# A change to a kernel

A Trainium2 kernel in raw Bass. Each change is traced through the code before it is run; then its result is given, and at the end why.

## The inputs

From the reference program:

~~~python
D_MODEL = 1024
BATCH = 1
SEQ = 512
DEPTH = 4
DEC_BATCH = 1
DEC_SEQ = 64
PAST_LEN = 256
CHUNK = 64
N_MIXERS = 3
N_SB = (DEPTH + 2) // 3
N_CONV = (DEPTH + 1) // 3
N_GLA = DEPTH // 3
SB_HEADS = 16
SB_HEAD_DIM = D_MODEL // SB_HEADS
SB_Q_BLOCK = 128
CONV_WIDTH = 3
GLA_HEADS = 4
GLA_KEY_DIM = D_MODEL // 2
GLA_VALUE_DIM = D_MODEL
GLA_DK = GLA_KEY_DIM // GLA_HEADS
GLA_DV = GLA_VALUE_DIM // GLA_HEADS
GLA_GATE_RANK = 16
GLA_GATE_NORMALIZER = 16.0
GLA_IN_DIM = 2 * GLA_KEY_DIM + 2 * GLA_VALUE_DIM + GLA_GATE_RANK
MLP_HIDDEN = 4 * D_MODEL
NORM_EPS = 1e-6
kernel_name = 'hybrid_stickbreak_shortconv_gla_stream_step'
_drawn_inputs = setup_inputs
def setup_inputs(seed: int = 0) -> dict:
    key = jax.random.key(seed)
    ks = jax.random.split(key, 24)
    f32 = jnp.float32
    def nrm(k, shape, scale=1.0):
        return jax.random.normal(k, shape, f32) * scale
    def w(k, shape, fan_in):
        return jax.random.normal(k, shape, f32) * (fan_in ** -0.5)
    def gain(k, shape):
        return 1.0 + 0.1 * jax.random.normal(k, shape, f32)
    return {
        'x_prompt': nrm(ks[0], (BATCH, SEQ, D_MODEL)),
        'x_sample': nrm(ks[1], (DEC_BATCH, DEC_SEQ, D_MODEL)),
        'cache_sb_k': nrm(ks[2], (N_SB, DEC_BATCH, PAST_LEN, SB_HEADS, SB_HEAD_DIM)),
        'cache_sb_v': nrm(ks[3], (N_SB, DEC_BATCH, PAST_LEN, SB_HEADS, SB_HEAD_DIM)),
        'state_conv': nrm(ks[4], (N_CONV, DEC_BATCH, CONV_WIDTH - 1, D_MODEL)),
        'state_gla': nrm(ks[5], (N_GLA, DEC_BATCH, GLA_HEADS, GLA_DK, GLA_DV), 0.5),
        'norm_mix': gain(ks[6], (DEPTH, D_MODEL)),
        'norm_mlp': gain(ks[7], (DEPTH, D_MODEL)),
        'sb_w_qkv': w(ks[8], (N_SB, D_MODEL, 3 * D_MODEL), D_MODEL),
        'sb_w_o': w(ks[9], (N_SB, D_MODEL, D_MODEL), D_MODEL),
        'conv_w_in': w(ks[10], (N_CONV, D_MODEL, 3 * D_MODEL), D_MODEL),
        'conv_w': w(ks[11], (N_CONV, CONV_WIDTH, D_MODEL), CONV_WIDTH),
        'conv_w_out': w(ks[12], (N_CONV, D_MODEL, D_MODEL), D_MODEL),
        'gla_w_in': w(ks[13], (N_GLA, D_MODEL, GLA_IN_DIM), D_MODEL),
        'gla_w_gk2': w(ks[14], (N_GLA, GLA_GATE_RANK, GLA_KEY_DIM), GLA_GATE_RANK),
        'gla_b_gk': nrm(ks[15], (N_GLA, GLA_KEY_DIM), 0.1),
        'gla_norm': gain(ks[16], (N_GLA, GLA_DV)),
        'gla_w_o': w(ks[17], (N_GLA, GLA_VALUE_DIM, D_MODEL), GLA_VALUE_DIM),
        'mlp_w_up': w(ks[18], (DEPTH, D_MODEL, MLP_HIDDEN), D_MODEL),
        'mlp_w_down': w(ks[19], (DEPTH, MLP_HIDDEN, D_MODEL), MLP_HIDDEN),
        'norm_final': gain(ks[20], (D_MODEL,)),
    }
def setup_inputs(seed=0):
    import zlib
    import numpy as np
    out = dict(_drawn_inputs(seed))
    spreads = {}
    factors = {}
    for name, (base, spread) in spreads.items():
        noise = np.random.default_rng([zlib.crc32(name.encode()), seed]).standard_normal(out[name].shape)
        drawn = base * np.exp(spread * noise) if base else spread * noise
        out[name] = __import__('jax').numpy.asarray(drawn.astype(out[name].dtype))
    for name, factor in factors.items():
        out[name] = (out[name] * factor).astype(out[name].dtype)
    return out
~~~

## The kernel

This version passes the check below. Parts that the changes do not touch are left out, as marked.

~~~python
from contextlib import ExitStack
import concourse.bass as bass
from concourse import mybir
F32 = mybir.dt.float32
F32R = mybir.dt.float32r
BF16 = mybir.dt.bfloat16
U8 = mybir.dt.uint8
ALU = mybir.AluOpType
ACT = mybir.ActivationFunctionType
P = 128
EPS = 1e-6
CLAMP = 2.0 ** 62
MASKED = -1e30
TRI = 8.0
D = 1024
KC = D // P
TP = 512
TS = 64
T = TP + TS
HALF = T // 2
NT = 5
SLAB = 256
HEADS = 16
HD = 64
# ... lines 25 to 30 left out
V_MIX, V_MLP, V_FIN, V_CONV, V_BG, V_GN, V_STATE, V_ROWS = 0, 32, 64, 72, 96, 100, 102, 118
# ... lines 32 to 38 left out
GH = 4
GDK, GDV = 128, 256
GT = GH * T
# ... lines 42 to 47 left out
def trunk(nc, x_prompt, x_sample, cache_sb_k, cache_sb_v, state_conv, state_gla, norm_mix, norm_mlp, sb_w_qkv, sb_w_o,
          conv_w_in, conv_w, conv_w_out, gla_w_in, gla_w_gk2, gla_b_gk, gla_norm, gla_w_o, mlp_w_up, mlp_w_down,
          norm_final, y_prompt, y_sample, sb_k_p, sb_v_p, sb_k_s, sb_v_s, conv_p, conv_s, gla_p, gla_s):
    with ExitStack() as ctx:
        def sb(name, shape, dt):
            return ctx.enter_context(nc.sbuf_tensor(name, shape, dt))
        def sem(name):
            return ctx.enter_context(nc.semaphore(name))
# ... lines 56 to 58 left out
        X = sb("X", [P, KC, T], F32)
# ... lines 60 to 63 left out
        ident = sb("ident", [P, P], F32)
        identb = sb("identb", [P, P], BF16)
        negones = sb("negones", [P, P], F32)
        tri = sb("tri", [P, P], F32)
        sums = sb("sums", [P, 2, P], F32R)
# ... lines 69 to 72 left out
        rank_raw = sb("rank_raw", [P, KC, 16], F32)
        dec = sb("dec", [P, GH, NT], F32)
        rt, rt_m, rt_l = (sb(n, [P, NT], F32) for n in ("rt", "rt_m", "rt_l"))
        e2 = sb("e2", [P, 2 * 580], F32)
        conv_y = sb("conv_y", [P, 578], F32)
# ... lines 78 to 83 left out
        mixs = passing("mixs", [P, 9216], F32)
        ahi = sb("ahi", [P, KC, T], F32R)
        alo = sb("alo", [P, KC, T], F32R)
        stg = passing("stg", [P, 9216], F32)
        rankw = passing("rankw", [P, 2, KC, P], F32R)
        hhi = sb("hhi", [P, KC, T], F32R)
        hlo = sb("hlo", [P, KC, T], F32R)
        duo = [ctx.enter_context(nc.psum_tensor(f"bank{i}", [P, D], F32)) for i in range(4)]
        bank = [duo[i // 2][:, 512 * (i % 2):512 * (i % 2) + 512] for i in range(8)]
# ... lines 93 to 97 left out
        slab_in = [sem("slab_in0"), sem("slab_in1")]
        w_hi = sem("w_hi")
        w_lo = sem("w_lo")
        chunk_done = sem("chunk_done")
        acc_free = sem("acc_free")
        sq_ready, ssq_add, xg_hi, xg_ready = sem("sq_ready"), sem("ssq_add"), sem("xg_hi"), sem("xg_ready")
        norm_sum, norm_v, norm_a = sem("norm_sum"), sem("norm_v"), sem("norm_a")
        hid_sq, hid_hi, hid_ready = sem("hid_sq"), sem("hid_hi"), sem("hid_ready")
        mix_hi, mix_ready = sem("mix_hi"), sem("mix_ready")
        x_in = [sem(f"x_in{i}") for i in range(NT)]
        vec_in, const_ready, pool_step = sem("vec_in"), sem("const_ready"), sem("pool_step")
        ident_ready, x_squared = sem("ident_ready"), sem("x_squared")
        tp_ready, ev_v, ev_a = sem("tp_ready"), sem("ev_v"), sem("ev_a")
        ck_in, cv_in = sem("ck_in"), sem("cv_in")
        z_ready, e_ready, l_ready, sp_ready = (sem(n) for n in ("z_ready", "e_ready", "l_ready", "sp_ready"))
        sp_hi, sp_lo, r_ready, a_ready, av_done = (sem(n) for n in ("sp_hi", "sp_lo", "r_ready", "a_ready", "av_done"))
        sbt_ready, sbt_v, sbt_a = sem("sbt_ready"), sem("sbt_v"), sem("sbt_a")
        u_ready, y_ready, g_ready, conv_pre = sem("u_ready"), sem("y_ready"), sem("g_ready"), sem("conv_pre")
        rank_in, wgk_in, gs_in = sem("rank_in"), sem("wgk_in"), sem("gs_in")
        rank_hi, rank_lo, rank_mm, gkl_ready, gk_mm, reset_ready = (sem(n) for n in
                                                                    ("rank_hi", "rank_lo", "rank_mm", "gkl_ready",
                                                                     "gk_mm", "reset_ready"))
        gate_n, gate_e, gate_c, gate_l, gate_m, gate_sum = (sem(n) for n in ("gate_n", "gate_e", "gate_c", "gate_l",
                                                                             "gate_m", "gate_sum"))
        og_e, og_c, og_l, og_m, og_s, og_g = (sem(n) for n in ("og_e", "og_c", "og_l", "og_m", "og_s", "og_g"))
        vt_tp, vt_v, vt_a = sem("vt_tp"), sem("vt_v"), sem("vt_a")
        kd_diff, kq_exp, qi_ready, kd_ready = (sem(n) for n in ("kd_diff", "kq_exp", "qi_ready",
# ... lines 125 to 132 stand in the diff
        y_ev, y_tp, y_raw, y_v, y_a, y_stored = (sem(n) for n in ("y_ev", "y_tp", "y_raw", "y_v", "y_a", "y_stored"))
        def cols(w):
            return w.rearrange("(k p) c -> p k c", p=P)
        mix_in = [cols(sb_w_qkv[0]), cols(conv_w_in[0]), cols(gla_w_in[0]), cols(sb_w_qkv[1])]
        mix_out = [cols(sb_w_o[0]), cols(conv_w_out[0]), cols(gla_w_o[0]), cols(sb_w_o[1])]
        def slabs(eng, count, body, peeled=0):
            for s in range(peeled):
# ... lines 140 to 144 left out
        CK = stg[:, 7168:9216].rearrange("p (j f) -> p j f", j=2)
        VT = mixs[:, 0:5120].rearrange("p (t f) -> p t f", t=NT)
        CV = mixs[:, 5120:7168].rearrange("p (j f) -> p j f", j=2)
        CKT = mixs[:, 7168:9216].rearrange("p (c k) -> p c k", c=KC)
        KT = flat(0, 8)[:, 0:4 * D].rearrange("p (t f) -> p t f", t=4)
        scr = flat(16, 24)
        def weighted(u):
            e = stg[:, (u + 1) * D:(u + 2) * D] if u < 3 else e2[:, 0:D] if u % 5 == 4 else scr[:, u % 5 * D:(u % 5 + 1) * D]
            return e.rearrange("p (e c) -> p e c", e=2)
        def parts(u):
            if u == UNITS - 1:
                both = split_q[:, 4 * T:8 * T]
            elif u % 4 == 3:
                both = split_r[:, 2 * D:4 * D]
            elif u % 4 == 2:
                both = hlo[:, :, :].rearrange("p c t -> p (c t)")[:, 2560:4608] if u < 12 else split_q[:, 0:4 * T]
            else:
                hi, lo = (w[:, 1].rearrange("p k c -> p (k c)")[:, u % 4 * D:(u % 4 + 1) * D] for w in (whi, wlo))
                return [v.rearrange("p (e c) -> p e c", e=2) for v in (hi, lo)]
            return [both[:, i * D:(i + 1) * D].rearrange("p (e c) -> p e c", e=2) for i in range(2)]
# ... lines 165 to 169 left out
        U = [e2[:, 580 * i:580 * i + 580] for i in range(2)]
        prompt, sample = slice(0, TP), slice(TP, T)
        def heads(t):
            return t.rearrange("p (h t) -> p h t", h=GH)
        def states(t):
            return t.rearrange("p (h e) -> p h e", h=GH)
        SS, SP_ = states(mixs[:, 5120:6144]), [states(mixs[:, 6144 + D * i:7168 + D * i]) for i in range(2)]
        Cs = stg[:, 0:GT]
        att = stg[:, GT:GT + 2048].rearrange("p (h t) -> p h t", h=GH)
# ... lines 179 to 191 stand in the diff
            if s == 4:
                return [(m, h) for h in range(GH + 1)]
            return [(s - 3, h) for h in ((0, 1), (2, 3, 4))[m] if h < GH or LEVELS[s - 3] != 64] if 5 <= s <= 10 else []
        def group(li, h):
            return 5 * li + h
        LEVEL_GROUPS = 5 * len(LEVELS) - 1
        G = big[:, 16:24, :]
# ... lines 199 to 201 left out
        def prompt_halves(t, h):
            v = t[:, h * T:h * T + TP].rearrange("p (b s) -> p b s", s=P)
            return v[:, :, 0:P // 2], v[:, :, P // 2:P]
        def peel(count, norm, last):
            return count if last or norm == 4 else 2 if norm is not None else 0
# ... lines 207 to 213 left out
        def _(sp):
            for t in range(NT):
                src = x_prompt[0, t * P:(t + 1) * P, :] if t < 4 else x_sample[0]
                n = P if t < 4 else TS
                sp.dma_start(flat(0, 9)[0:n, t * D:(t + 1) * D], src).then_inc(x_in[t], 16)
# ... lines 219 to 242 left out
            for t in range(NT):
                dst, n = (y_prompt[0, t * P:(t + 1) * P, :], P) if t < 4 else (y_sample[0], TS)
# ... lines 245 to 251 left out
        def _(pe):
# ... lines 253 to 431 left out
            def linear_hooks(s, m):
# ... lines 433 to 455 left out
                elif s >= 4:
                    for li, h in level_groups(s, m):
# ... lines 458 to 461 left out
                        elif li and h == 0:
                            pe.wait_ge(lv_q, li)
                            pe.wait_ge(lv_k, li)
# ... lines 465 to 468 left out
                        for i in range(4):
                            at_, w = (h * T + i * P, P) if h < GH else (i * T + TP, TS)
# ... lines 471 to 474 left out
                            mm = pe.matmul(b[0:P if h < GH else TS, i * w:(i + 1) * w], ks[:, at_:at_ + (P if h < GH else TS)],
                                           q, start=True, stop=True)
                        mm.then_inc(gl_mm, 1)
            def linear_attention(layer):
                base = first_slab(layer)
                def reuse(n):
                    if n >= 8:
                        pe.wait_ge(vt_a if n % 2 else vt_v, (n - 8) // 2 + 1)
                    return bank[(4 + n) % 8]
                pe.wait_ge(gl_cp, LEVEL_GROUPS)
                for n in range(10):
# ... lines 486 to 489 left out
                    for c in range(4):
                        mm = pe.transpose(b[0:w, c * P:(c + 1) * P], big[:, 8 + 4 * g + c, t * P:t * P + w], ident[:])
                    mm.then_inc(vt_tp, 1)
                pe.wait_ge(kd_ready, 1)
                for t in range(NT):
                    w, b = P if t < 4 else TS, reuse(10 + t)
# ... lines 496 to 543 stand in the diff
                return pe.transpose(bk[0:w, i:i + P], big[:, c, t * P:t * P + w], ident[:])
            def y_transposes(s, m):
                if (s, m) == (2, 0):
                    pe.wait_ge(y_ev, 4)
                    for t in range(4):
                        for c in range(4):
                            mm = y_chunk(t, c, bank[4 + t])
# ... lines 551 to 562 left out
            def tails_out_(s, m):
                if (s, m) == (0, 0):
                    pe.wait_ge(tails_ready, KC)
                    pe.transpose(bank[4][0:4 * KC, 0:P], tails[:].rearrange("p j i c -> p (j i c)"), ident[:]).then_inc(tails_tp, 1)
# ... lines 567 to 591 left out
            pe.wait_ge(ssq_add, 9 * 8 + KC)
            row_sums(ssq, True)
            pe.wait_ge(sq_ready, 8 * 8 + KC)
# ... lines 595 to 599 left out
        def _(act):
# ... lines 601 to 644 left out
            def token_squares(t):
                n = P if t < 4 else TS
                act.wait_ge(x_in[t], 16)
                act.activation(stg[0:n, 0:D], flat(0, 9)[0:n, t * D:(t + 1) * D], ACT.Square,
                               accum_out=x_sq[0:n, t:t + 1]).then_inc(x_squared, 1)
# ... lines 650 to 670 left out
            def keys_out(sb_index):
                def between(s, m):
                    for n in KEYS_AT[2 * s + m]:
                        if n % 2:
                            t, g = n // 2, n % 2
                            w = P if t < 4 else TS
                            dst = KT[:, t, g * 512:(g + 1) * 512] if t < 4 else e2[0:TS, g * 512:(g + 1) * 512]
# ... lines 678 to 727 left out
            def convolution(s, m):
                if s % 3 == 2:
                    c = 2 * (s // 3) + m
                    act.wait_ge(g_ready, c + 1)
                    act.activation(hhi[:, c, :], big[:, c, :], ACT.Copy).then_inc(mix_hi, 1)
            def decays(li):
                act.wait_ge(lv_l, li)
                act.wait_ge(lv_r, li)
# ... lines 736 to 738 left out
                act.activation(d, d, ACT.Exp, scale=1 / 16).then_inc(lv_e, 1)
            def linear_hooks(s, m):
                def gate_exp(r):
                    act.wait_ge(gate_n, r + 1)
                    act.activation(dt3[:, 2 * r:2 * r + 2, :], Cs3[:, 2 * r:2 * r + 2, :], ACT.Exp).then_inc(gate_e, 1)
                def gate_ln(r):
                    act.wait_ge(gate_c, r + 1)
                    d = dt3[:, 2 * r:2 * r + 2, :]
                    act.activation(d, d, ACT.Ln, bias=1.0).then_inc(gate_l, 1)
# ... lines 748 to 755 left out
                if s == 10 and m == 0:
                    act.wait_ge(gl_mm, group(7, 0))
                    act.activation(LV[0], Cs, ACT.Exp, scale=-1 / 16).then_inc(kq_exp, 1)
                    ends = Cs3[:, :, 0:TP].rearrange("p h (t s) -> p h t s", t=4)[:, :, :, P - 1]
                    act.activation(dec[:, :, 0:4], ends, ACT.Exp, scale=-1 / 16).then_inc(kq_exp, 1)
                    act.activation(dec[:, :, 4:5], Cs3[:, :, T - 1:T], ACT.Exp, scale=-1 / 16).then_inc(kq_exp, 1)
                if s == 11 and m == 0:
                    act.wait_ge(kd_diff, 1)
                    act.activation(LV[1], LV[1], ACT.Exp, scale=1 / 16).then_inc(kq_exp, 1)
                if 6 <= s <= 9 and m == 0:
                    r = s - 6
                    act.wait_ge(og_m, r + 1)
                    act.activation(sig[r % 2], sig[r % 2], ACT.Exp, scale=-1.0).then_inc(og_s, 1)
                if 5 <= s <= 8:
                    r = s - 5
                    if m == 0:
                        if r >= 2:
                            act.wait_ge(og_g, 2 * (r - 1))
                        act.wait_ge(acc_free, 2 * (first_slab(2) + s) + 4)
                        act.activation(sig[r % 2], G[:, 2 * r:2 * r + 2, :], ACT.Exp, scale=-1.0).then_inc(og_e, 1)
                    else:
                        act.wait_ge(og_c, r + 1)
                        act.activation(sig[r % 2], sig[r % 2], ACT.Ln, bias=1.0).then_inc(og_l, 1)
# ... lines 779 to 816 stand in the diff
                    w = P if t < 4 else TS
                    act.wait_ge(y_tp, t + 1)
                    act.activation(VT[0:w, t, 0:512], bank[4 + t % 4][0:w, :], ACT.Copy).then_inc(y_raw, 1)
            for layer in range(4):
                base = first_slab(layer)
                run(base, IN_SLABS, nothing, norm=2 * layer,
                    between=convolution if layer == 1 else linear_hooks if layer == 2 else None)
# ... lines 824 to 827 left out
                def residual(b, i, gain):
                    def epilogue(s, m):
                        act.wait_ge(ssq_add, 9 * i + 2 * s + m + 1)
                        act.wait_ge(acc_free, 2 * (b + s) + m + 5)
                        if gain is not None:
# ... lines 833 to 835 left out
                def hidden(b, g):
                    def epilogue(s, m):
                        act.wait_ge(acc_free, 2 * (b + s) + m + 5)
                        c = 2 * s + m
                        act.activation(sq_h[m], relu_t[m], ACT.Square).then_inc(hid_sq, 1)
                        act.activation(at(hhi, c), relu_t[m], ACT.Square).then_inc(hid_hi, 1)
# ... lines 842 to 856 left out
            act.activation(rt_l[:], rt_m[:], ACT.Ln).then_inc(norm_a, 1)
            act.wait_ge(norm_a, 2 * 8 + 1)
            act.activation(rt[:], rt_l[:], ACT.Exp, scale=-0.5).then_inc(norm_a, 1)
            act.wait_ge(norm_v, 5 * 8 + 5)
            for t in range(NT):
                w, bk = (P, bank[4 + t]) if t < 4 else (TS, bank[0])
                act.wait_ge(y_tp, NT + t + 1)
                act.activation(VT[0:w, t, 512:1024], bk[0:w, :], ACT.Copy, scale=rt[0:w, t:t + 1]).then_inc(y_a, 1)
        @block.vector
        def _(dve):
            dve.sem_inc(w_lo, 2)
            dve.sem_inc(acc_free, 4)
            def split(n, u):
                dve.wait_ge(w_hi, n + 1)
                dve.tensor_tensor(wlo[:, u], raw[:, u], whi[:, u].bitcast(F32), ALU.subtract).then_inc(w_lo, 1)
# ... lines 872 to 900 left out
            def inverse_root(i):
                dve.wait_ge(norm_sum, i + 1)
                for h in range(2):
                    ins = dve.tensor_scalar(ms[:, h * HALF:(h + 1) * HALF], bank[6 + h][:, 0:HALF], -1 / (TRI * D), EPS,
# ... lines 905 to 918 left out
            def project_out(layer):
                def epilogue(s, u, m):
                    if layer == 1 and isinstance(s, int) and (s, m) == (0, 0):
                        dve.wait_ge(kv_stored, 16 * 4)
                    for h in range(2):
                        hs = slice(h * HALF, (h + 1) * HALF)
                        dst, acc = part(big, in_chunk(layer, s, m), hs), bank[2 * m + h][:, 0:HALF]
                        if layer in (0, 3) and 2 * s + m < 8:
                            ins = dve.scalar_tensor_tensor(dst, acc, HD ** -0.5, rstd[:, hs], ALU.mult, ALU.mult)
                        elif layer == 2 and 2 * s + m < GH:
                            ins = dve.scalar_tensor_tensor(dst, acc, float(GDK) ** -0.5, rstd[:, hs], ALU.mult, ALU.mult)
                        else:
                            ins = dve.tensor_tensor(dst, acc, rstd[:, hs], ALU.mult)
# ... lines 932 to 940 left out
            def keys_out(sb_index):
                def between(s, m):
                    for n in KEYS_AT[2 * s + m]:
                        if n % 2 == 0:
                            t, g = n // 2, n % 2
                            w = P if t < 4 else TS
                            dst = KT[:, t, g * 512:(g + 1) * 512] if t < 4 else e2[0:TS, g * 512:(g + 1) * 512]
# ... lines 948 to 1011 left out
            def lo_part(layer, c, src):
                dve.wait_ge(mix_hi, 8 * layer + c + 1)
                dve.tensor_tensor(hlo[:, c, :], src, hhi[:, c, :].bitcast(F32), ALU.subtract).then_inc(mix_ready, 1)
            def right_exponents(li):
# ... lines 1016 to 1018 left out
                if half == 64:
                    for h in range(GH):
                        (cl, cr), (_, dr) = prompt_halves(Cs, h), prompt_halves(d, h)
                        ins = dve.tensor_tensor(dr, cl[:, :, 63:64].to_broadcast([P, 4, 64]), cr, ALU.subtract)
                else:
                    (cl, cr), (_, dr) = halves(Cs, half), halves(d, half)
                    mid = cl[:, :, half - 1:half].to_broadcast([P, GT // (2 * half), half])
                    ins = dve.tensor_tensor(dr, mid, cr, ALU.subtract)
                ins.then_inc(lv_r, 1)
            def decayed_queries(li):
                half, d = LEVELS[li], LV[li % 2]
                dve.wait_ge(lv_e, li)
                if half == 64:
                    for h in range(GH):
                        dr, qr = prompt_halves(d, h)[1], prompt_halves(Q, h)[1]
                        ins = dve.tensor_tensor(dr, qr, dr, ALU.mult)
                else:
                    dr, qr = halves(d, half)[1], halves(Q, half)[1]
                    ins = dve.tensor_tensor(dr, qr, dr, ALU.mult)
                ins.then_inc(lv_q, 1)
            def merge_group(li, h):
                half, n = LEVELS[li], group(li, h)
                rows, w = (P, P) if h < GH else (TS, TS)
                a, b = att[:, h, :] if h < GH else ats[:, :, :].rearrange("p h t -> p (h t)"), bank[4 + n % 4]
                dve.wait_ge(gl_mm, n + 1)
                if half == 0:
                    m = ident[0:rows, 0:w].unsqueeze(1).to_broadcast([rows, 4, w])
                    dve.tensor_tensor(a.rearrange("p (t s) -> p t s", t=4), b[0:rows, 0:4 * w].rearrange("p (t s) -> p t s", t=4),
                                      m, ALU.mult).then_inc(gl_cp, 1)
                else:
                    a = a.rearrange("p (t b s) -> p t b s", t=4, s=2 * half)[:, :, :, half:2 * half]
                    src = b[0:rows, 0:2 * w].rearrange("p (t b s) -> p t b s", t=4, s=half)
                    m = lmask[0:rows, li, 0:w // 2].rearrange("p (b s) -> p b s", s=half).unsqueeze(1)
                    dve.wait_ge(gl_cp, n)
                    dve.copy_predicated(a, m.to_broadcast([rows, 4, w // (2 * half), half]), src).then_inc(gl_cp, 1)
            def linear_hooks(s, m):
# ... lines 1055 to 1058 left out
                def gate_scan(r):
# ... lines 1060 to 1065 left out
                    for c in (2 * r, 2 * r + 1):
                        dve.tensor_tensor_scan(Cs3[:, c, :], reset, dt3[:, c, :], 0.0, ALU.mult,
                                               ALU.add).then_inc(gate_sum, 1)
                if (s, m) == (0, 1):
                    dve.wait_ge(rank_hi, 1)
                    dve.tensor_tensor(rankw[:, 1, :, 0:16], rank_raw[:], rankw[:, 0, :, 0:16].bitcast(F32),
                                      ALU.subtract).then_inc(rank_lo, 1)
                if (s, m) == (1, 1):
                    dve.wait_ge(rank_mm, 1)
                    for h in range(2):
                        hs = slice(h * HALF, (h + 1) * HALF)
                        ins = dve.tensor_tensor(gkl[:, hs], bank[6 + h][0:16, 0:HALF], rstd[0:16, hs], ALU.mult)
                    ins.then_inc(gkl_ready, 1)
                if s == 2:
                    dve.wait_ge(gk_mm, m + 1)
                    for i in range(2):
                        c = 2 * m + i
                        for h in range(2):
                            ins = dve.tensor_scalar(Cs3[:, c, h * HALF:(h + 1) * HALF], bank[4 + 2 * i + h][:, 0:HALF], -1.0,
                                                    vec[:, V_BG + c:V_BG + c + 1], ALU.mult, ALU.subtract)
                    ins.then_inc(gate_n, 1)
                if (s, m) in ((2, 1), (3, 0)):
                    gate_clamp(s - 2)
                if s == 3:
                    gate_scan(m)
# ... lines 1091 to 1105 stand in the diff
                    for i in range(2):
                        c = 2 * r + i
                        dve.scalar_tensor_tensor(G[:, c, :], G[:, c, :], vec[:, V_GN + c % 2:V_GN + c % 2 + 1],
                                                 sig[r % 2][:, i, :], ALU.mult, ALU.mult).then_inc(og_g, 1)
                if 5 <= s <= 8:
                    r = s - 5
                    if m == 0:
                        dve.wait_ge(og_e, r + 1)
                        dve.tensor_scalar(sig[r % 2], sig[r % 2], CLAMP, None, ALU.min).then_inc(og_c, 1)
                    else:
                        dve.wait_ge(og_l, r + 1)
                        dve.scalar_tensor_tensor(sig[r % 2], G[:, 2 * r:2 * r + 2, :], -1.0, sig[r % 2], ALU.mult,
                                                 ALU.max).then_inc(og_m, 1)
                if (s, m) == (10, 1):
                    dve.wait_ge(kq_exp, 1)
                    dve.wait_ge(lv_q, 7)
                    dve.tensor_tensor(Q, Q, LV[0], ALU.mult).then_inc(qi_ready, 1)
                if (s, m) == (11, 0):
                    dve.wait_ge(kq_exp, 4)
# ... lines 1125 to 1139 stand in the diff
                        dve.wait_ge(o_mm, t)
                    if t:
                        dve.wait_ge(s_new, 4 * t)
                    for h in range(GH):
                        src = bank[4 + h // 2][:, (h % 2) * GDV:(h % 2 + 1) * GDV]
                        if t == 0:
                            dve.tensor_copy(SP_[0][:, h, :], src).then_inc(s_new, 1)
                        else:
# ... lines 1148 to 1180 stand in the diff
                    dve.tensor_copy(tails_t[:], bank[4][0:4 * KC, 0:P]).then_inc(tails_out, 1)
            for layer in range(4):
                base = first_slab(layer)
                run(base, IN_SLABS, project_out(layer), norm=2 * layer,
                    between=convolution if layer == 1 else linear_hooks if layer == 2 else None, unrolled=layer in (0, 3))
                if layer in (0, 3):
                    stick_breaking(layer, layer // 3)
                elif layer == 2:
                    linear_attention(layer)
                def residual(b, i, gain):
                    def epilogue(s, u, m):
# ... lines 1192 to 1194 left out
                        for h in range(2):
                            hs = slice(h * HALF, (h + 1) * HALF)
                            ins = dve.tensor_tensor(part(X, j, hs), bank[2 * m + h][:, 0:HALF], part(X, j, hs),
                                                    ALU.add)
                        ins.then_inc(acc_free, 1)
# ... lines 1200 to 1203 left out
                        elif gain is not None:
                            normed(i, j, gain)
                    return epilogue
                def hidden(b, g):
                    def epilogue(s, u, m):
                        c = 2 * s + m
                        n = 8 * (GROUPS * layer + g)
                        for h in range(2):
                            hs = slice(h * HALF, (h + 1) * HALF)
                            ins = dve.scalar_tensor_tensor(relu_t[m][:, hs], bank[2 * m + h][:, 0:HALF], 0.0, rstd[:, hs],
                                                           ALU.max, ALU.mult)
                        ins.then_inc(acc_free, 1)
                        dve.wait_ge(hid_hi, n + c + 1)
                        dve.tensor_tensor(at(hlo, c), sq_h[m], at(hhi, c).bitcast(F32),
                                          ALU.subtract).then_inc(hid_ready, 1)
# ... lines 1219 to 1233 left out
            dve.tensor_scalar(rt_m[0:TS, 4:5], bank[1][0:TS, 4:5], -1 / (TRI * D), EPS, ALU.mult,
                              ALU.add).then_inc(norm_v, 1)
# ... lines 1236 to 1244 left out
        def _(pool):
# ... lines 1246 to 1320 left out
            def convolution(layer):
                state = vec[:, V_STATE:V_STATE + 16].rearrange("p (i c) -> p c i", i=2)
# ... lines 1323 to 1339 left out
            def tails_stored():
                pool.wait_ge(tails_out, 1)
                for i in range(2):
                    for j, dst in ((0, conv_p), (1, conv_s)):
                        row = (2 * j + i) * KC
                        pool.dma_start(dst[0, 0, i].rearrange("(c p) -> c p", p=P), tails_t[row:row + KC, :]).then_inc(stored, 16)
            def linear_attention(layer):
                base = first_slab(layer)
                def left_exponents(li):
                    half, d = LEVELS[li], LV[li % 2]
                    if li >= 3:
                        pool.wait_ge(gl_mm, group(li - 1, 0))
                    if half == 64:
                        for h in range(GH):
                            (cl, _), (dl, _) = prompt_halves(Cs, h), prompt_halves(d, h)
                            ins = pool.tensor_tensor(dl, cl, cl[:, :, 63:64].to_broadcast([P, 4, 64]), ALU.subtract)
                    else:
                        (cl, _), (dl, _) = halves(Cs, half), halves(d, half)
                        mid = cl[:, :, half - 1:half].to_broadcast([P, GT // (2 * half), half])
                        ins = pool.tensor_tensor(dl, cl, mid, ALU.subtract)
                    ins.then_inc(lv_l, 1)
                def decayed_keys(li):
                    half, d = LEVELS[li], LV[li % 2]
                    pool.wait_ge(lv_e, li)
                    if half == 64:
                        for h in range(GH):
                            dl, kl = prompt_halves(d, h)[0], prompt_halves(K, h)[0]
                            ins = pool.tensor_tensor(dl, kl, dl, ALU.mult)
                    else:
                        dl, kl = halves(d, half)[0], halves(K, half)[0]
                        ins = pool.tensor_tensor(dl, kl, dl, ALU.mult)
                    ins.then_inc(lv_k, 1)
                pool.wait_ge(gate_sum, GH)
                left_exponents(1)
                pool.wait_ge(acc_free, 2 * (base + 4) + 4)
                for li in range(1, len(LEVELS)):
                    decayed_keys(li)
                    if li + 1 < len(LEVELS):
                        left_exponents(li + 1)
                pool.wait_ge(gl_mm, LEVEL_GROUPS)
                for h in range(GH):
                    c4, k4 = (t[:, h * T:h * T + TP].rearrange("p (t s) -> p t s", s=P) for t in (Cs, LV[1]))
                    pool.tensor_tensor(k4, c4, c4[:, :, P - 1:P].to_broadcast([P, 4, P]), ALU.subtract)
                    ins = pool.tensor_tensor(LV[1][:, h * T + TP:(h + 1) * T], Cs3[:, h, TP:T],
                                             Cs3[:, h, T - 1:T].to_broadcast([P, TS]), ALU.subtract)
# ... lines 1385 to 1399 stand in the diff
                elif layer == 1:
                    convolution(layer)
                else:
                    linear_attention(layer)
                b = first_slab(layer) + IN_SLABS
                pool.wait_ge(chunk_done, 2 * b + 4)
# ... lines 1406 to 1415 left out
                if layer == 1:
                    made(pool.memset(rankw[:, :, :, :].bitcast(F32), 0.0))
                    pool.wait_ge(rank_in, 16)
                    pool.tensor_copy(rankw[:, 0, :, 0:16], rank_raw[:]).then_inc(rank_hi, 1)
                    pool.dma_start(wgk, gla_w_gk2[0]).then_inc(wgk_in, 16)
                    made(pool.memset(reset, 1.0))
                    pool.memset(reset[:, 0:T:P], 0.0).then_inc(reset_ready, 1)
# ... lines 1423 to 1442 left out
    for i, shape in enumerate(OUTPUTS):
# ... lines 1444 to 1447 left out
~~~

## The check

Each version is built for the chip and then run in the instruction-level simulator with its race detector on. The run must end, and the outputs must be finite and agree with the reference within bounds. A version can fail by a data race, a semaphore race, a deadlock, NaN or inf, wrong values, a read of memory that it has not written, or a refusal by the build. The simulator fills memory that was never written with NaN and refuses most reads of bytes that still belong to an earlier tile. The race detector takes semaphore waits and drains, with what follows from them, as order. Queue order serves between TensorE's matmuls and transposes, except in the row-tile case below; on another engine it does not order a compute instruction's write after an earlier compute instruction's read, whatever the distance. It also counts as data races, when nothing orders them, two engines on one PSUM bank and 32-partition quadrant, reads included; two matmuls from different row tiles of one tiling mode into one bank and quadrant; and two Pool instructions in which different Q7 cores both read or both write the same 16 partitions, the cores being counted from each operand's start partition. A wait on an engine's compute instruction covers its earlier compute instructions. Most reads of SBUF or PSUM bytes last written under another tensor's name are refused, padding included.

## Change 1, to the kernel above

~~~diff
--- before.py
+++ after.py
@@ -125,8 +125,9 @@
                                                                           "kd_ready"))
         gl_mm, gl_cp = sem("gl_mm"), sem("gl_cp")
         lv_l, lv_r, lv_e, lv_q, lv_k = sem("lv_l"), sem("lv_r"), sem("lv_e"), sem("lv_q"), sem("lv_k")
-        o_mm, o_out, s_mm, s_new, gsum = sem("o_mm"), sem("o_out"), sem("s_mm"), sem("s_new"), sem("gsum")
-        gn_v, gn_a = sem("gn_v"), sem("gn_a")
+        o_mm, s_mm, s_new = sem("o_mm"), sem("s_mm"), sem("s_new")
+        o_sq, o_ms, o_ln, o_rs, o_sc, ot_mm, o_gated, o_hi = (sem(n) for n in ("o_sq", "o_ms", "o_ln", "o_rs", "o_sc", "ot_mm",
+                                                                              "o_gated", "o_hi"))
         stored = sem("stored")
         tails_ready, tails_tp, tails_out = sem("tails_ready"), sem("tails_tp"), sem("tails_out")
         kv_stored = sem("kv_stored")
@@ -179,13 +180,17 @@
         ats = stg[0:TS, GT + 2048:2 * GT].rearrange("p (h t) -> p h t", h=GH)
         LV = [stg[:, (2 + i) * GT:(3 + i) * GT] for i in range(2)]
         Cs3, dt3 = heads(Cs), heads(LV[0])
-        KD_t = stg[:, 2 * GT:2 * GT + 2560].rearrange("p (t f) -> p t f", t=NT)
+        def decayed_tile(t):
+            return heads(K)[:, :, t * P:(t + 1) * P] if t < 4 else conv_y[0:TS, 0:512].rearrange("p (h s) -> p h s", h=GH)
         early = flat(8, 12)
         reset, wgk, gkl = early[:, 0:T], early[0:16, T:T + 512], early[0:16, 1088:1088 + T]
         sig = [t.rearrange("p (c t) -> p c t", c=2) for t in (e2[:, 0:2 * T], flat(12, 14))]
         Q, K = flat(0, 4), flat(4, 8)
         O = big[:, 8:16, :]
-        GMS, RG, RL = mixs[:, 8192:8704], mixs[:, 8704:9216], conv_y[:, 0:512]
+        OT = [mixs[:, 8192:9216], e2[:, 0:D]]
+        small = rank_raw[:, :, :].rearrange("p k c -> p (k c)")
+        o_sums, o_mean, o_log, o_rstd, o_tmp = (small[:, 20 * i:20 * i + 20] for i in range(5))
+        eps, unused = small[:, 100:101], stg[:, 8192:9216]
         def tile_cols(t):
             return slice(t * P, t * P + (P if t < 4 else TS))
         def level_groups(s, m):
@@ -496,48 +501,50 @@
                     for h in range(GH):
                         mm = pe.transpose(b[0:w, h * P:(h + 1) * P], K[:, h * T + t * P:h * T + t * P + w], ident[:])
                     mm.then_inc(vt_tp, 1)
-                pe.wait_ge(vt_v, 8)
-                pe.wait_ge(vt_a, 7)
-                def group_sums(t):
-                    w, b = P if t < 4 else TS, bank[6 + t % 2]
-                    sq = e2[:, 0:8 * w].rearrange("p (c t) -> p c t", c=8)
-                    pe.wait_ge(o_out, t + 1)
-                    if t >= 2:
-                        pe.wait_ge(gn_v, 4 * (t - 2) + 1)
-                    for h in range(GH):
-                        for j in range(2):
-                            mm = pe.matmul(b[:, h * w:(h + 1) * w], negones[:], sq[:, 2 * h + j, :], start=(j == 0),
-                                           stop=(j == 1))
-                    mm.then_inc(gsum, 1)
-                for t in range(NT):
+                def added_state(t):
                     w = P if t < 4 else TS
-                    bo = bank[0:2] if t % 2 == 0 else bank[2:4]
-                    state = SS if t == 4 else SP_[(t - 1) % 2]
                     if t:
                         pe.wait_ge(s_new, 4 * t)
+                    else:
+                        pe.wait_ge(vt_v, 6)
+                        pe.wait_ge(vt_a, 5)
+                    if t == 4:
+                        pe.wait_ge(gs_in, 16)
                     for h in range(GH):
-                        mm = pe.matmul(bank[4 + h // 2][:, (h % 2) * GDV:(h % 2 + 1) * GDV], KD_t[0:w, t, h * P:(h + 1) * P],
+                        mm = pe.matmul(bank[4 + h // 2][:, (h % 2) * GDV:(h % 2 + 1) * GDV], decayed_tile(t)[0:w, h, :],
                                        VT[0:w, t, h * GDV:(h + 1) * GDV], start=True, stop=True)
                     mm.then_inc(s_mm, 1)
+                def outputs(t):
+                    w = P if t < 4 else TS
                     if t == 0:
+                        pe.wait_ge(vt_v, 8)
+                        pe.wait_ge(vt_a, 7)
                         pe.wait_ge(qi_ready, 1)
-                        pe.wait_ge(gs_in, 16)
                     if t >= 2:
-                        pe.wait_ge(o_out, t - 1)
+                        pe.wait_ge(o_sc, t - 1)
+                    state = SS if t == 4 else SP_[(t - 1) % 2]
                     for h in range(GH):
-                        for j in range(2):
-                            i = 2 * h + j
-                            out = bo[i // 4][:, (i % 4) * P:(i % 4) * P + P] if t < 4 else bo[0][:, i * TS:(i + 1) * TS]
-                            if t:
-                                pe.matmul(out, state[:, h, j * P:(j + 1) * P], Q[:, h * T + t * P:h * T + t * P + w],
-                                          start=True, stop=False)
-                            a = att[:, h, t * P:(t + 1) * P] if t < 4 else ats[:, h, :]
-                            mm = pe.matmul(out, VT[0:w, t, h * GDV + j * P:h * GDV + (j + 1) * P], a,
-                                           start=(t == 0), stop=True)
+                        out = bank[2 * (t % 2) + h // 2][0:w, (h % 2) * GDV:(h % 2 + 1) * GDV]
+                        if t:
+                            pe.matmul(out, Q[:, h * T + t * P:h * T + t * P + w], state[:, h, :], start=True, stop=False)
+                        mm = pe.matmul(out, att[:, h, t * P:(t + 1) * P] if t < 4 else ats[:, h, :],
+                                       VT[0:w, t, h * GDV:(h + 1) * GDV], start=(t == 0), stop=True)
                     mm.then_inc(o_mm, 1)
+                def turned(t):
+                    w = P if t < 4 else TS
+                    pe.wait_ge(o_sc, t + 1)
                     if t:
-                        group_sums(t - 1)
-                group_sums(NT - 1)
+                        pe.wait_ge(o_gated, t)
+                    for c in range(KC):
+                        mm = pe.transpose(bank[6 + c // 4][:, c % 4 * w:(c % 4 + 1) * w], OT[t % 2][0:w, c * P:(c + 1) * P],
+                                          ident[0:w, 0:w])
+                    mm.then_inc(ot_mm, 1)
+                for t in range(NT):
+                    added_state(t)
+                    outputs(t)
+                    if t:
+                        turned(t - 1)
+                turned(NT - 1)
             def y_chunk(t, c, bk):
                 w = P if t < 4 else TS
                 i = c % 4 * P
@@ -779,38 +786,55 @@
             def linear_attention(layer):
                 for n in range(1, 15, 2):
                     act.wait_ge(vt_tp, n + 1)
+                    src = bank[(4 + n) % 8]
                     if n < 10:
                         g, t = n // 5, n % 5
                         dst = VT[0:P if t < 4 else TS, t, g * 512:(g + 1) * 512]
+                        act.activation(dst, src[0:dst.shape[0], :], ACT.Copy).then_inc(vt_a, 1)
                     else:
-                        dst = KD_t[0:P, n - 10, :]
-                    act.activation(dst, bank[(4 + n) % 8][0:dst.shape[0], :], ACT.Copy).then_inc(vt_a, 1)
-                def norm(t):
+                        act.activation(decayed_tile(n - 10), src.rearrange("p (h s) -> p h s", h=GH),
+                                       ACT.Copy).then_inc(vt_a, 1)
+                def squares(t):
                     w = P if t < 4 else TS
-                    gms, rg, rl = (x[:, 0:GH * w] for x in (GMS, RG, RL))
-                    act.wait_ge(gn_v, 4 * t + 1)
-                    act.activation(rl, gms, ACT.Ln).then_inc(gn_a, 1)
-                    act.wait_ge(gn_a, 3 * t + 1)
-                    act.activation(rg, rl, ACT.Exp, scale=-0.5).then_inc(gn_a, 1)
-                    act.wait_ge(gn_a, 3 * t + 2)
-                    act.activation(rl, rg, ACT.Square).then_inc(gn_a, 1)
+                    act.wait_ge(o_mm, t + 1)
+                    for h in range(GH):
+                        ins = act.activation(unused[0:w, h * GDV:(h + 1) * GDV],
+                                             bank[2 * (t % 2) + h // 2][0:w, (h % 2) * GDV:(h % 2 + 1) * GDV], ACT.Square,
+                                             accum_out=o_sums[0:w, GH * t + h:GH * t + h + 1])
+                    ins.then_inc(o_sq, 1)
+                def root(t):
+                    w, c = P if t < 4 else TS, slice(GH * t, GH * t + GH)
+                    act.wait_ge(o_sq, t + 1)
+                    if t == 0:
+                        act.wait_ge(o_ms, 1)
+                    act.activation(o_log[0:w, c], o_sums[0:w, c], ACT.Ln, scale=1 / GDV, bias=eps[0:w, :]).then_inc(o_ln, 1)
+                    act.wait_ge(o_ln, 2 * t + 1)
+                    act.activation(o_rstd[0:w, c], o_log[0:w, c], ACT.Exp, scale=-0.5).then_inc(o_ln, 1)
+                def scaled(t):
+                    w = P if t < 4 else TS
+                    act.wait_ge(o_rs, 3 * t + 3)
+                    if t >= 2:
+                        act.wait_ge(ot_mm, t - 1)
+                    for h in range(GH):
+                        ins = act.activation(OT[t % 2][0:w, h * GDV:(h + 1) * GDV],
+                                             bank[2 * (t % 2) + h // 2][0:w, (h % 2) * GDV:(h % 2 + 1) * GDV], ACT.Copy,
+                                             scale=o_rstd[0:w, GH * t + h:GH * t + h + 1])
+                    ins.then_inc(o_sc, 1)
+                def rounded(t):
+                    act.wait_ge(o_gated, t + 1)
+                    act.activation(hhi[:, 0:4, tile_cols(t)], O[:, 0:4, tile_cols(t)], ACT.Copy).then_inc(o_hi, 1)
                 for t in range(NT):
-                    w, bo = P if t < 4 else TS, bank[0:2] if t % 2 == 0 else bank[2:4]
-                    sq = e2[:, 0:8 * w].rearrange("p (c t) -> p c t", c=8)
-                    act.wait_ge(o_mm, t + 1)
-                    for dst, f in ((O[:, :, tile_cols(t)], ACT.Copy), (sq, ACT.Square)):
-                        if t and f is ACT.Square:
-                            act.wait_ge(gsum, t)
-                        n = 8 if t == 4 else 4
-                        for g in range(8 // n):
-                            ins = act.activation(dst[:, n * g:n * g + n, :], bo[g][:, :].rearrange("p (c t) -> p c t", c=n), f)
-                    ins.then_inc(o_out, 1)
+                    squares(t)
+                    root(t)
                     if t:
-                        norm(t - 1)
-                norm(NT - 1)
-                for c in range(KC):
-                    act.wait_ge(gn_v, 4 * NT)
-                    act.activation(hhi[:, c, :], O[:, c, :], ACT.Copy).then_inc(mix_hi, 1)
+                        rounded(t - 1)
+                    scaled(t)
+                for c in range(4, KC):
+                    act.activation(hhi[:, c, prompt], O[:, c, prompt], ACT.Copy)
+                rounded(NT - 1)
+                for c in range(4, KC):
+                    act.activation(hhi[:, c, sample], O[:, c, sample], ACT.Copy).then_inc(o_hi, 1)
+                act.sem_inc(mix_hi, KC)
                 act.wait_ge(stored, 16 * 6)
             def y_unscaled(s, m):
                 for t in range(4) if (s, m) == (2, 0) else (4,) if (s, m) == (2, 1) else ():
@@ -1091,15 +1115,17 @@
                     if m:
                         dve.wait_ge(gate_sum, GH)
                         right_exponents(1)
-                if (s, m) == (4, 0):
-                    decayed_queries(1)
+                        for li, h in level_groups(4, 0):
+                            merge_group(li, h)
+                        decayed_queries(1)
                 if 4 <= s <= 9:
                     if m == 0:
                         right_exponents(s - 2)
                     else:
                         decayed_queries(s - 2)
-                for li, h in level_groups(s, m):
-                    merge_group(li, h)
+                if (s, m) != (4, 0):
+                    for li, h in level_groups(s, m):
+                        merge_group(li, h)
                 if 6 <= s <= 9 and m == 0:
                     r = s - 6
                     dve.wait_ge(og_s, r + 1)
@@ -1125,15 +1151,17 @@
                     dve.wait_ge(lv_k, 7)
                     dve.tensor_tensor(K, K, LV[1], ALU.mult).then_inc(kd_ready, 1)
             def linear_attention(layer):
+                dve.memset(eps, EPS).then_inc(o_ms, 1)
                 for n in range(0, 15, 2):
                     dve.wait_ge(vt_tp, n + 1)
+                    src = bank[(4 + n) % 8]
                     if n < 10:
                         g, t = n // 5, n % 5
                         dst = VT[0:P if t < 4 else TS, t, g * 512:(g + 1) * 512]
+                        dve.tensor_copy(dst, src[0:dst.shape[0], :]).then_inc(vt_v, 1)
                     else:
-                        t = n - 10
-                        dst = KD_t[0:P if t < 4 else TS, t, :]
-                    dve.tensor_copy(dst, bank[(4 + n) % 8][0:dst.shape[0], :]).then_inc(vt_v, 1)
+                        dst = decayed_tile(n - 10)
+                        dve.tensor_copy(dst, src[0:dst.shape[0], :].rearrange("p (h s) -> p h s", h=GH)).then_inc(vt_v, 1)
                 def new_state(t):
                     dve.wait_ge(s_mm, t + 1)
                     if t >= 2:
@@ -1148,33 +1176,51 @@
                             old = SS if t == 4 else SP_[(t - 1) % 2]
                             dve.scalar_tensor_tensor(SP_[t % 2][:, h, :], old[:, h, :], dec[:, h, t:t + 1], src, ALU.mult,
                                                      ALU.add).then_inc(s_new, 1)
-                def sums(t):
-                    w = P if t < 4 else TS
-                    dve.wait_ge(gsum, t + 1)
-                    dve.tensor_scalar(GMS[:, 0:GH * w], bank[6 + t % 2][:, 0:GH * w], -1 / (TRI * GDV), EPS, ALU.mult,
-                                      ALU.add).then_inc(gn_v, 1)
-                def normed_tile(t):
-                    w = P if t < 4 else TS
-                    gms, rg, rl = (x[:, 0:GH * w] for x in (GMS, RG, RL))
-                    dve.wait_ge(gn_a, 3 * t + 3)
-                    dve.scalar_tensor_tensor(rl, rl, -0.5, gms, ALU.mult, ALU.mult).then_inc(gn_v, 1)
-                    dve.wait_ge(gn_v, 4 * t + 2)
-                    dve.scalar_tensor_tensor(rg, rl, 1.5, rg, ALU.add, ALU.mult).then_inc(gn_v, 1)
-                    dve.wait_ge(gn_v, 4 * t + 3)
-                    dve.wait_ge(g_ready, KC + t + 1)
-                    o = O[:, :, tile_cols(t)].rearrange("p (h j) t -> p h j t", j=2)
-                    dve.tensor_tensor(o, o, rg.rearrange("p (h t) -> p h t", h=GH).unsqueeze(2).to_broadcast([P, GH, 2, w]),
-                                      ALU.mult).then_inc(gn_v, 1)
+                def mean(t):
+                    w, c = P if t < 4 else TS, slice(GH * t, GH * t + GH)
+                    dve.wait_ge(o_sq, t + 1)
+                    dve.tensor_scalar(o_mean[0:w, c], o_sums[0:w, c], 1 / GDV, EPS, ALU.mult, ALU.add).then_inc(o_ms, 1)
+                def root(t):
+                    w, c = P if t < 4 else TS, slice(GH * t, GH * t + GH)
+                    y, tmp = o_rstd[0:w, c], o_tmp[0:w, c]
+                    dve.wait_ge(o_ln, 2 * t + 2)
+                    dve.tensor_tensor(tmp, y, y, ALU.mult).then_inc(o_rs, 1)
+                    dve.wait_ge(o_ms, t + 2)
+                    dve.wait_ge(o_rs, 3 * t + 1)
+                    dve.scalar_tensor_tensor(tmp, tmp, -0.5, o_mean[0:w, c], ALU.mult, ALU.mult).then_inc(o_rs, 1)
+                    dve.wait_ge(o_rs, 3 * t + 2)
+                    dve.scalar_tensor_tensor(y, tmp, 1.5, y, ALU.add, ALU.mult).then_inc(o_rs, 1)
+                def gated(t):
+                    w, c = P if t < 4 else TS, tile_cols(t)
+                    dve.wait_ge(ot_mm, t + 1)
+                    for g in range(2):
+                        ins = dve.tensor_tensor(O[:, 4 * g:4 * g + 4, c], bank[6 + g][:, 0:4 * w].rearrange("p (c t) -> p c t", c=4),
+                                                G[:, 4 * g:4 * g + 4, c], ALU.mult)
+                    ins.then_inc(o_gated, 1)
+                def low(t):
+                    dve.wait_ge(o_hi, t + 1)
+                    for c in range(4) if t == 4 else (slice(0, 4),):
+                        ins = dve.tensor_tensor(hlo[:, c, tile_cols(t)], O[:, c, tile_cols(t)],
+                                                hhi[:, c, tile_cols(t)].bitcast(F32), ALU.subtract)
+                        if t == 4:
+                            ins.then_inc(mix_ready, 1)
                 dve.wait_ge(kq_exp, 3)
+                dve.wait_ge(og_g, KC)
                 new_state(0)
-                new_state(1)
                 for t in range(NT):
-                    sums(t)
-                    if t + 2 < NT:
-                        new_state(t + 2)
-                    normed_tile(t)
-                for c in range(KC):
-                    lo_part(layer, c, O[:, c, :])
+                    if t:
+                        gated(t - 1)
+                    mean(t)
+                    root(t)
+                    if t + 1 < NT:
+                        new_state(t + 1)
+                    if t:
+                        low(t - 1)
+                gated(NT - 1)
+                low(NT - 1)
+                for c in range(4, KC):
+                    dve.wait_ge(o_hi, NT + c - 3)
+                    dve.tensor_tensor(hlo[:, c, :], O[:, c, :], hhi[:, c, :].bitcast(F32), ALU.subtract).then_inc(mix_ready, 1)
             def tails_rows(s, m):
                 if (s, m) == (0, 0):
                     dve.wait_ge(tails_tp, 1)
@@ -1385,15 +1431,9 @@
                 ins.then_inc(kd_diff, 1)
                 pool.wait_ge(chunk_done, 2 * (base + IN_SLABS) + 3)
                 pool.dma_start(SS, state_gla[0, 0].rearrange("h k e -> k h e")).then_inc(gs_in, 16)
-                pool.wait_ge(og_g, KC)
-                for t in range(NT):
-                    o = O[:, :, tile_cols(t)]
-                    pool.wait_ge(o_out, t + 1)
-                    pool.tensor_tensor(o, o, G[:, :, tile_cols(t)], ALU.mult).then_inc(g_ready, 1)
-                    if t >= 3:
-                        pool.wait_ge(s_new, 4 * (t + 1))
-                        pool.dma_start((gla_p if t == 3 else gla_s)[0, 0].rearrange("h k e -> k h e"),
-                                       SP_[t % 2][:, :, :]).then_inc(stored, 16)
+                for t, dst in ((3, gla_p), (4, gla_s)):
+                    pool.wait_ge(s_new, 4 * (t + 1))
+                    pool.dma_start(dst[0, 0].rearrange("h k e -> k h e"), SP_[t % 2][:, :, :]).then_inc(stored, 16)
             for layer in range(4):
                 if layer in (0, 3):
                     stick_breaking(layer, layer // 3)
~~~

### Trace

1. Hunks in order.
 - Semaphores: `o_out, gsum, gn_v, gn_a` leave; `o_sq, o_ms, o_ln, o_rs, o_sc, ot_mm, o_gated, o_hi` arrive (net +4).
 - Views: `decayed_tile` (K, and `conv_y` for t=4), `OT` (mixs 8192:9216, e2 0:1024), `small` in `rank_raw`, `unused` = stg 8192:9216.
 - TensorE: state sums in banks 4/5, token-major outputs in 0-3, turns in 6/7.
 - ScalarE: evacuation into K, squares, root, scaling, rounding to `hhi`, `sem_inc(mix_hi, KC)`.
 - VectorE hooks: level-0 merges and `decayed_queries(1)` move from (4,0) to (3,1).
 - VectorE attention: `eps` memset, evacuation, mean, Newton step, gating, `hlo`.
 - Pool: gating and its waits go; the two state stores stay.

2. Semaphore count: the printed names come to somewhat over 100. The Trainium skill's big-picture page gives 256 per core, of which some are reserved; four more should fit.

3. View bounds. stg: `Cs` 0:2304, `att` 2304:4352, `ats` 4352:4608, LV[0] 4608:6912, LV[1] 6912:9216. So `unused` lies in LV[1], whose last reader is `dve.tensor_tensor(K, K, LV[1], ALU.mult).then_inc(kd_ready, 1)`. `squares(0)` waits for `o_mm`, which TensorE raises after `pe.wait_ge(kd_ready, 1)`. Closed. `small` is 8*16 = 128 wide: five fields of 20, then `eps` at 100. In bounds.

4. Can `rank_raw` still be read when `eps` is written? Pool reads it for `rank_hi`, and VectorE waits for that. VectorE's own read raises `rank_lo`, but queue order alone does not protect the later write. TensorE's rank product consumes that low part; VectorE waits `rank_mm` at (1,1). The TensorE wait on `rank_lo` is among left-out lines, though the semaphore has no other printed purpose. Later `rank_hi`/`rank_mm`/`gl_mm` waits precede the memset anyway.

5. K in place. Tile t's four transposes read columns h*576+128t, then one `vt_tp`; the copy writes those same columns as [128,4,128]. n=10 (t=0) and 12 (t=2) fall to VectorE, 11 and 13 to ScalarE, 14 (t=4) goes to `conv_y[0:64, 0:512]` as [64,4,128]. Each overwrite follows all reads of its tile; earlier level matmuls precede on TensorE, and `lv_k` 7 covers Pool's reads.

6. First state sum. `vt_v` 6 covers n=0,2,4,6,8,10; `vt_a` 5 covers n=1..9 odd. So all VT and K tile 0 are ready, and banks 4/5 (n=8, 9) are drained. `outputs(0)` waits `vt_v` 8, `vt_a` 7: banks 0, 1 (n=12, 13), 2 (n=14) and 6/7 (n=10, 11) are drained, and tiles 1-4 written. Closed.

7. Output orientation: lhsT `att` [s,t] with rhs VT [s,256] gives [t,256]; lhsT Q [128,w] with state [128,256] gives the same shape. Head 1's `start` clears bits in head 0's bank, but head 0's pair has finished, so its sum survives. For t=4 the operands are 64 rows, all starting at partition 0. `turned` puts OT chunk c=2h+j into [128,w], matching O's chunk order.

8. PSUM ownership. t=0: TensorE writes 0/1; ScalarE reads twice and raises `o_sc`. t=2 rewrites 0/1 after `o_sc` 1; t=4 after `o_sc` 3. Banks 4/5 are rewritten after `s_new` 4t. Banks 6/7 are rewritten after `o_gated` t. VectorE never touches 0-3 here, so no reader pair meets.

9. State rotation. `new_state(2)` writes SP_[0] after `o_mm` 2 (outputs(1) read it); `new_state(3)` writes SP_[1] after `o_mm` 3; `new_state(4)` writes SP_[0] after `o_mm` 4. Pool's t=3 store reads SP_[1], which nothing in the tile loop rewrites after `new_state(3)`. SS: `gs_in` now precedes added_state(4), and VectorE's read follows through `s_mm` 5.

10. Norm counts. `o_ms`: memset 1, mean(t) makes t+2, as waited. `o_ln`: 2t+1, 2t+2. `o_rs`: 3t+1, 3t+2, 3t+3; the final write of `y` follows its first read by the `o_rs` wait. `unused` is rewritten at t+1 after `act.wait_ge(o_sq, t + 1)` of tile t. The arithmetic y(1.5 - 0.5·mean·y²) is right; the sums are positive, so Ln meets no bad input.

11. OT reuse. e2 held `sig[0]`; VectorE's last read precedes `o_rs` 6, which scaled(1) awaits. OT[0] at t=2 waits `ot_mm` 1, t=4 waits `ot_mm` 3. OT[1] at t=3 waits `ot_mm` 2. Closed.

12. Cycle test in the tile loop, t=1: TensorE state(1) needs `s_new` 4, done by new_state(0). outputs(1) raises `o_mm` 2; ScalarE squares and roots. turned(0) needs `o_sc` 1, already given. VectorE gated(0), mean(1), root(1), then new_state(2) needs `s_mm` 3, TensorE's next act after turned(0), with `s_new` 8 from new_state(1), made in trip 0. ScalarE rounded(0) needs `o_gated` 1, then scaled(1). Last: turned(4) needs `o_sc` 5 and `o_gated` 4, both reachable. No cycle.

13. Rounding. `o_hi` reaches 4 from tiles 0-3, 5 from rounded(4), then 6..9 for c=4..7. The untagged prompt copies precede 6, and VectorE waits `NT + c - 3` = 6..9. `mix_ready` gets 4+4 = 8, in chunk order. The one at c=0 comes after all of `hlo` chunk 0.

14. Does `act.sem_inc(mix_hi, KC)` signal early? The PSUM page of the Trainium skill warns that a sequencer-only increment is no completion signal. Layer 2 no longer calls `lo_part`, so no printed line takes layer 2 data from `mix_hi`; it restores the count to 24 for layer 3. Whether TensorE waits on it directly is left out; `mix_ready` carries both halves.

15. Removed Pool increments: `g_ready` loses NT, and its removed `KC + t + 1` wait goes too. The layer 1 waits come earlier. `og_g` KC is now awaited by VectorE. `stored` still gets two increments in this routine, so 16*6 stands.

16. The moved merges: does VectorE at (3,1) block something TensorE needs before its (4,0) groups? `level_groups(4,0)` is li=0, h=0..4, waits `gl_mm` 1..5. Level 0 needs Q and K, whose last chunk is the (3,1) epilogue; the accumulator for (4,0) needs the (3,0) epilogue. With the hook after its epilogue, both precede. TensorE's fifth group needs `gl_cp` 1, given by the first merge, so the moved loop feeds it. Slab 4's `w_lo` split must come before this hook; the body of `run` is left out.

17. `decayed_queries(1)` follows the merges and waits `lv_e` 1; `lv_r` 1 was raised just before them and `lv_l` 1 needs only `gate_sum`. Merge order is still 0..4, then level 1, so `gl_cp` numbering is intact, and (4,0) is skipped exactly once.

18. Forecast: every printed count, bank and reuse closes. The riskiest new access is K overwritten in place, closed by `act.wait_ge(vt_tp, n + 1)` and its VectorE twin. The remaining doubt is a deadlock at hook (3,1), if the hidden loop places the split or epilogue after it; nothing printed shows that. A pass is expected.

Verdict before the run: it passes the check (chance of passing: 73 in 100).

### Result

The version passed the check. It also gave the right result on a Trainium2 chip.

## Why change 1 passed

A near version failed with a data race:

~~~text
RaceCondition: Single-core race (core 0)
READ(mixs) without proper synchronization with prior op WRITE(mixs) that updates gs_in to 16, but this READ only waited on gs_in >= 0. The prior op is SDMA packets on SWDGE queue 0 (qPoolDynamic) engines 0,1,2,3,4,5,6,7,8,9,10,11,12,13,14,15 (#19 on engine 0).
Prior Instruction I-25335 :  PL DMACopy wait:S[chunk_done]>=219 out=[dt.float32@mixs_set+5120:[[9216, 128], [256, 4], [1, 256]]] in=[dt.float32@in_state_gla_set:[[256, 128], [32768, 4], [1, 256]]] queue=qPoolDynamic mode=Copy oob_is_err=True cce_op=AluOpType.bypass single_packet=False ant_dge_precooked=False  update:S[gs_in]+=16
[cut]
~~~

From that version to this one:

~~~diff
--- before.py
+++ after.py
@@ -509,4 +509,6 @@
                         pe.wait_ge(vt_v, 6)
                         pe.wait_ge(vt_a, 5)
+                    if t == 4:
+                        pe.wait_ge(gs_in, 16)
                     for h in range(GH):
                         mm = pe.matmul(bank[4 + h // 2][:, (h % 2) * GDV:(h % 2 + 1) * GDV], decayed_tile(t)[0:w, h, :],
@@ -519,6 +521,4 @@
                         pe.wait_ge(vt_a, 7)
                         pe.wait_ge(qi_ready, 1)
-                    if t == 4:
-                        pe.wait_ge(gs_in, 16)
                     if t >= 2:
                         pe.wait_ge(o_sc, t - 1)
~~~

The easiest break is the sample state at t=4. `new_state(4)` on VectorE reads `SS` as `old`, yet VectorE has no `gs_in` wait among the printed lines. Pool loads `SS` by DMA. The order reaches VectorE only through TensorE: `added_state(4)` runs `pe.wait_ge(gs_in, 16)`, then the matmuls and `mm.then_inc(s_mm, 1)`, and `dve.wait_ge(s_mm, t + 1)` takes value 5.

In the near version the same wait stood in `outputs(4)`, after that increment. `outputs(4)`'s own read of `SS` was still covered, but `s_mm` 5 no longer carried the load. The other waits of `new_state(4)`, `o_mm` 4 and `s_new` 16, are also met before TensorE reaches the `gs_in` wait. The message reports a READ of `mixs` that "only waited on gs_in >= 0" against the DMACopy into `mixs_set+5120`, which is `SS`. It does not name the reader; VectorE's `scalar_tensor_tensor` is the likely one, since TensorE had waited.

Before the change, TensorE waited `gs_in` at t == 0 ahead of every later `s_mm`, so `s_mm` 5 was covered. The deciding rule comes from the check's text and the message: waits order, with what follows from them, and a consumer inherits a DMA wait only if it precedes the increment consumed.

The trace in hindsight. The forecast was right. Step 9 decided it: "`gs_in` now precedes added_state(4), and VectorE's read follows through `s_mm` 5", exactly the order the near version lost. Step 18 ranked the overwrite of K as riskier; that access is closed too, but the near failure lay in `SS`. One statement is too wide: step 7 says that for t=4 "the operands are 64 rows", which holds for `ats` and `VT[0:w, ...]`, while the `Q` and `state` operands still span 128 partitions; the [64,256] output shape and the verdict stand. Steps 4, 14 and 16 leaned on left-out lines: TensorE's `rank_lo` wait, a direct TensorE wait on `mix_hi`, and the order inside `run`. The simulator pass settles the feared deadlock at hook (3,1) for that run, and the separate chip run also gave the right result.

To carry over. When a wait on a DMA semaphore is moved on one engine, list every other engine that reads the loaded bytes, and check that the wait still precedes the increment through which each reader inherits it.
